# A change to a kernel

A Trainium2 kernel in raw Bass. Each change is traced through the code before it is run; then its result is given, and at the end why.

## The inputs

From the reference program:

~~~python
D_MODEL = 2048
BATCH = 1
SEQ = 256
DEPTH = 1
DEC_BATCH = 8
DEC_SEQ = 16
PAST_LEN = 128
CHUNK = 64
N_META = 16
D_CONV = D_MODEL // 2
CONV_W = 3
D_SSM = D_MODEL // 2
SSM_H = 16
SSM_G = D_SSM // SSM_H
SSM_P = 64
N_EGROUPS = 4
EXPERTS_PER_GROUP = 8
N_EXPERTS = N_EGROUPS * EXPERTS_PER_GROUP
TOP_K_IN_GROUP = 2
D_EXPERT = D_MODEL // 8
EPS = 1e-6
D_IN = 3 * D_CONV + D_SSM + 2 * D_MODEL
DT_MIN = 1e-3
DT_MAX = 1e-1
kernel_name = "gated_conv_s5_hmoe_stream_step"
_drawn_inputs = setup_inputs
def setup_inputs(seed: int = 0) -> dict:
    key = jax.random.key(seed)
    ks = jax.random.split(key, 32)
    f32 = jnp.float32
    nrm = lambda k, shape, scale: jax.random.normal(k, shape, f32) * scale
    n_idx = jnp.arange(SSM_P, dtype=f32)
    log_dt = jax.random.uniform(ks[9], (DEPTH, SSM_G), f32, math.log(DT_MIN), math.log(DT_MAX))
    return {
        "x_prompt": nrm(ks[0], (BATCH, SEQ, D_MODEL), 1.0),
        "x_sample": nrm(ks[1], (DEC_BATCH, DEC_SEQ, D_MODEL), 1.0),
        "state_conv": nrm(ks[2], (DEPTH, DEC_BATCH, CONV_W - 1, D_CONV), 1.0),
        "state_ssm_re": nrm(ks[3], (DEPTH, DEC_BATCH, SSM_G, SSM_P), 0.1),
        "state_ssm_im": nrm(ks[4], (DEPTH, DEC_BATCH, SSM_G, SSM_P), 0.1),
        "meta_tokens": nrm(ks[5], (N_META, D_MODEL), 1.0),
        "norm1": 1.0 + nrm(ks[6], (DEPTH, D_MODEL), 0.02),
        "w_in": nrm(ks[7], (DEPTH, D_MODEL, D_IN), D_MODEL ** -0.5),
        "conv_w": nrm(ks[8], (DEPTH, CONV_W, D_CONV), CONV_W ** -0.5),
        "lam_re": -0.5 + nrm(ks[10], (DEPTH, SSM_G, SSM_P), 0.01),
        "lam_im": math.pi * n_idx + nrm(ks[11], (DEPTH, SSM_G, SSM_P), 0.01),
        "log_dt": log_dt,
        "ssm_b_re": nrm(ks[12], (DEPTH, SSM_G, SSM_P, SSM_H), (2 * SSM_H) ** -0.5),
        "ssm_b_im": nrm(ks[13], (DEPTH, SSM_G, SSM_P, SSM_H), (2 * SSM_H) ** -0.5),
        "ssm_c_re": nrm(ks[14], (DEPTH, SSM_G, SSM_H, SSM_P), (2 * SSM_P) ** -0.5),
        "ssm_c_im": nrm(ks[15], (DEPTH, SSM_G, SSM_H, SSM_P), (2 * SSM_P) ** -0.5),
        "ssm_d": nrm(ks[16], (DEPTH, D_SSM), 1.0),
        "w_glu": nrm(ks[17], (DEPTH, D_SSM, D_SSM), D_SSM ** -0.5),
        "w_conv_out": nrm(ks[18], (DEPTH, D_CONV, D_MODEL), D_CONV ** -0.5),
        "w_ssm_out": nrm(ks[19], (DEPTH, D_SSM, D_MODEL), D_SSM ** -0.5),
        "w_o": nrm(ks[20], (DEPTH, D_MODEL, D_MODEL), D_MODEL ** -0.5),
        "norm2": 1.0 + nrm(ks[21], (DEPTH, D_MODEL), 0.02),
        "w_coarse": nrm(ks[22], (DEPTH, D_MODEL, N_EGROUPS), D_MODEL ** -0.5),
        "w_fine": nrm(ks[23], (DEPTH, D_MODEL, N_EXPERTS), D_MODEL ** -0.5),
        "w_gate": nrm(ks[24], (DEPTH, N_EXPERTS, D_MODEL, D_EXPERT), D_MODEL ** -0.5),
        "w_up": nrm(ks[25], (DEPTH, N_EXPERTS, D_MODEL, D_EXPERT), D_MODEL ** -0.5),
        "w_down": nrm(ks[26], (DEPTH, N_EXPERTS, D_EXPERT, D_MODEL), D_EXPERT ** -0.5),
        "final_norm": 1.0 + nrm(ks[27], (D_MODEL,), 0.02),
    }
def setup_inputs(seed=0):
    import zlib
    import numpy as np
    out = dict(_drawn_inputs(seed))
    spreads = {}
    factors = {}
    for name, (base, spread) in spreads.items():
        noise = np.random.default_rng([zlib.crc32(name.encode()), seed]).standard_normal(out[name].shape)
        drawn = base * np.exp(spread * noise) if base else spread * noise
        out[name] = __import__('jax').numpy.asarray(drawn.astype(out[name].dtype))
    for name, factor in factors.items():
        out[name] = (out[name] * factor).astype(out[name].dtype)
    return out
~~~

## The kernel

This version passes the check below. Parts that the changes do not touch are left out, as marked.

~~~python
from contextlib import ExitStack
import concourse.bass as bass
# ... lines 3 to 8 stand in the diff
ACT = mybir.ActivationFunctionType
AX = mybir.AxisListType
P = 128
L = 16
UW = 256
# ... lines 14 to 20 stand in the diff
PI = 3.141592653589793
PI_SAFE = 3.1415925
FAR = 1 << 20
def build(nc, ins, outs):
    (x_prompt, x_sample, state_conv, state_re, state_im, meta, norm1, w_in, conv_w, lam_re, lam_im, log_dt,
     b_re, b_im, c_re, c_im, ssm_d, w_glu, w_co, w_so, w_o, norm2, w_coarse, w_fine, w_gate, w_up, w_down,
     final_norm) = ins
    (y_prompt, y_sample, nconv_p, nre_p, nim_p, nconv_s, nre_s, nim_s) = outs
    D = w_in.shape[1]
    DH = w_glu.shape[1]
# ... lines 31 to 33 left out
    T = NCH * L
    KD, KH = D // P, DH // P
    NG, NP_, NH = b_re.shape[1], b_re.shape[2], b_re.shape[3]
    NST = NG * NP_ // P
    SPF = NST // KH
    NE = w_gate.shape[1]
    NEG = w_coarse.shape[2]
    EPG = NE // NEG
    NR = NEG + NE
    DE = w_gate.shape[3]
    Q = 4
    TQ = T // Q
    JQ = L // Q
    MORE = -(-T // C)
    NITEM = MORE * NE
# ... lines 49 to 52 left out
    with ctx:
        def sb(name, shape, dt=F32):
            return ctx.enter_context(nc.sbuf_tensor(name, shape, dt))
        def sem(name):
            return ctx.enter_context(nc.semaphore(name))
# ... lines 58 to 61 left out
        tab = dram("tab", (C * NITEM, 2), U32)
# ... lines 63 to 81 left out
        stat = sb("stat", [P, 8, Q])
        base = (nc.sbuf_base + 31) // 32 * 32
        end = nc.sbuf_usable_end
        def at(name, off, shape, dt=F32):
            n = 4
            for s in shape[1:]:
                n *= s
            assert base + off + n <= end, (name, base + off + n, end)
            return nc.alloc_sbuf_tensor_at(name, shape, dt, offset=base + off)
        UNIT = UK * UW
        UB = UNIT * 4
        TB = T * 4
# ... lines 94 to 141 left out
        a_h = a_t + Q * D * 4
        htok = at("htok", a_t, [P, Q, D])
        xt2 = at("xt2", a_h, [P, Q, D])
        assert a_h >= a_xs and a_h + Q * D * 4 <= a_bc + 2 * KH * P * 4
        a_w = a_h + Q * D * 4
        hT = at("hT", a_w, [P, 2, 2, T])
        g2b = at("g2b", a_w + 4 * TB, [P, D])
        a_k = a_w + 4 * TB + D * 4
        SQ1 = D * 3 // 4
        mjunk = at("mjunk", a_m, [P, SQ1])
        mraw_a = at("mraw_a", 6 * 2 * UB, [P, MRAW // 2, UNIT])
        mraw_b = at("mraw_b", a_h, [P, MRAW // 2, UNIT])
        mraw = [t[:, x, :] for t in (mraw_a, mraw_b) for x in range(MRAW // 2)]
        M_ORDER = (1, 2, 0, 3, 4, 5)
# ... lines 156 to 171 stand in the diff
        wk = at("wk", a_k + 1024, [P, 2, Q])
        flag = at("flag", a_k + 1024 + 64, [P, 1], I32)
        wr = at("wr", a_k + 1152, [P, KD, NR])
        xst = at("xst", a_k + 1152 + KD * NR * 4, [P, Q, UW])
        rt = lambda name, off, shape, dt=F32: at(name, a_spl + SPL * UB + off, shape, dt)
        lg = rt("lg", 0, [P, Q, NR])
        cpad = rt("cpad", 1024, [P, Q, 8])
        m8 = rt("m8", 1280, [P, Q, 8])
        i8 = rt("i8", 1536, [P, Q, 8], U32)
        lmask = rt("lmask", 1792, [P, Q, EPG, NEG])
        lfg = rt("lfg", 2816, [P, Q, EPG])
        v8 = rt("v8", 3072, [P, Q, 8])
        j8 = rt("j8", 3328, [P, Q, 8], U32)
# ... lines 185 to 216 stand in the diff
        idn = sem("idn")
        far_in = sem("far_in")
        tab_ok = sem("tab_ok")
# ... lines 220 to 222 left out
        a_in_ = sem("a_in_")
# ... lines 224 to 226 left out
        ptr = sem("ptr")
        ptr_read = sem("ptr_read")
# ... lines 229 to 237 stand in the diff
        loc = sem("loc")
        loc_done = sem("loc_done")
# ... lines 240 to 243 left out
        yw = sem("yw")
        gel_done = sem("gel_done")
# ... lines 246 to 253 stand in the diff
        hrow = [sem("hrow0"), sem("hrow1")]
        res_done, xst_done, wr_done, mg_done = sem("res_done"), sem("xst_done"), sem("wr_done"), sem("mg_done")
        ldx_done, bb_done, ctz, zl_done, f_sq = (sem("ldx_done"), sem("bb_done"), sem("ctz"), sem("zl_done"),
# ... lines 257 to 263 stand in the diff
        g_done = sem("g_done")
        v_done, v_out = sem("v_done"), sem("v_out")
        r_exp, r_arg = sem("r_exp"), sem("r_arg")
# ... lines 267 to 275 stand in the diff
        ix_done = sem("ix_done")
        xg_in = sem("xg_in")
        xg_tr = sem("xg_tr")
        xh_done, xl_done = sem("xh_done"), sem("xl_done")
        silu_done, am_done, a_tr, ah_done, al_done = (sem("silu_done"), sem("am_done"), sem("a_tr"),
                                                      sem("ah_done"), sem("al_done"))
        yo_done, yo_out = sem("yo_done"), sem("yo_out")
# ... lines 283 to 289 stand in the diff
        def ge(eng, s, v):
            if not (isinstance(v, int) and v <= 0):
                eng.wait_ge(s, v)
        class Own:
            def __init__(self, eng, s, start=0):
                self.eng, self.s, self.n, self.base = eng, s, 0, start
            def __call__(self, ins):
                ins.then_inc(self.s, 1)
                self.n += 1
                self.eng.wait_ge(self.s, self.base + self.n)
# ... lines 300 to 314 left out
        NH2, ND2 = KH // 2, KD // 2
# ... lines 316 to 334 left out
        def bcast(v, n):
            return v.rearrange("(a d) -> a d", a=1).to_broadcast([P, n])
# ... lines 337 to 341 left out
        def _(sp):
# ... lines 343 to 390 left out
            def mload(n, src, k):
                s = cursor[0] % MRAW
                cursor[0] += 1
                if isinstance(n, int) and n == 2:
                    sp.wait_ge(htr, ND2)
                    sp.wait_ge(h_ss, 2 * Q)
                if isinstance(n, int) and n == 3:
                    for q in range(Q):
                        sp.wait_ge(v_done, q + 1)
                        sp.dma_start(vbuf[q * TQ:(q + 1) * TQ, :], xt2[0:TQ, q, :]).then_inc(v_out, 16)
                    sp.wait_ge(v_out, 16 * Q)
# ... lines 402 to 422 left out
            load_d(6 * NE - 2, NE - 1)
            sp.wait_ge(yo_out, 16 * NE)
# ... lines 425 to 430 stand in the diff
                        n = e + (ps - 1) * NE
                        sp.wait_ge(o_ye, n + 1)
                        sp.dma_start(ogu[:, 0], w_gate_v[e]).then_inc(o_w, 16)
                        sp.dma_start(ogu[:, 1], w_up_v[e]).then_inc(o_w, 16)
# ... lines 435 to 441 stand in the diff
                for j in range(q * JQ, (q + 1) * JQ):
# ... lines 443 to 453 stand in the diff
        def _(act):
            for r0, src in ((0, norm1[0].rearrange("(k p) -> k p", p=P)),
# ... lines 456 to 464 left out
            def hi(n):
# ... lines 466 to 469 left out
                act.activation(spH[:, s, :], raw[:, s, :], ACT.Copy).then_inc(hi_done, 1)
# ... lines 471 to 476 left out
            def bu_prepare(ft, par):
                ge(act, bu_done, 8 * (ft - 1))
                act.activation(btc[:, par], BT[:, ft], ACT.Copy).then_inc(cpy_done, 1)
                act.activation(usc[:, par], xs[:, ft], ACT.Copy).then_inc(cpy_done, 1)
                ge(act, y_done, ft - 1)
                for half in range(2):
                    p0, c0 = 64 * half, NH * half
                    act.activation(ctc[p0:p0 + 64, par].rearrange("p c (s h) -> p c s h", h=32)[:, :, :, c0:c0 + NH],
                                   CT[p0:p0 + 64, ft], ACT.Copy).then_inc(cpy_done, 1)
            def bu_read_(ft, par):
                for s in range(SPF):
                    for c in range(2):
                        act.wait_ge(bu_done, ft * 8 + 2 * s + c + 1)
                        act.activation(st[:, par, :, c, s, :],
                                       PS[:, B_BU + (2 * s + c) % 3, 0:T].rearrange("p (j h) -> p j h", h=NCH),
                                       ACT.Copy).then_inc(bu_read, 1)
# ... lines 493 to 498 left out
            for q in range(Q):
# ... lines 500 to 502 left out
                act.activation(sq[0:TQ, :], xt[0:TQ, q, :], ACT.Square,
                               accum_out=stat[0:TQ, 0, q:q + 1]).then_inc(ss_done, 1)
# ... lines 505 to 599 left out
            act.dma_start(g2b[:, :], bcast(norm2[0], D)).then_inc(g2_in, 16)
            act.wait_ge(out_in, 16 * 10)
            act.wait_ge(xt2_in, 16 * 3 * L)
            def squares(x, c0, c1):
                for q in range(Q):
                    ge(act, h_ss, Q * x // 4 + q)
                    act.activation(mjunk[0:TQ, 0:c1 - c0], htok[0:TQ, q, c0:c1], ACT.Square,
                                   accum_out=stat[0:TQ, x, q:q + 1]).then_inc(h_ss, 1)
            def w_o_group(i, h, tail):
# ... lines 609 to 612 left out
                act.activation(xst[0:TQ], xt2[0:TQ, :, bass.ds(g * UW, UW)], ACT.Copy).then_inc(xst_done, 1)
# ... lines 614 to 618 left out
                act.activation(hT[:, h], PS[:, 2 * h:2 * h + 2, 0:T], ACT.Copy).then_inc(hT_done, 1)
# ... lines 620 to 630 left out
            act.wait_ge(h_rs, 1)
            act.activation(stat[0:TQ, 2, :], stat[0:TQ, 1, :], ACT.Sqrt).then_inc(a_in_, 1)
            act.wait_ge(rn_done, 1)
            act.wait_ge(g_done, ND2)
# ... lines 635 to 637 left out
            act.wait_ge(r_arg, 1)
            act.activation(cex[0:TQ], cex[0:TQ], ACT.Exp).then_inc(r_exp, 1)
            act.wait_ge(r_arg, 2)
            act.activation(rs[0:TQ, 3, :], rs[0:TQ, 2, :], ACT.Exp).then_inc(r_exp, 1)
            cursor = [0]
            def mhi_(n0, e, s, free=None):
                r = cursor[0] % MRAW
                cursor[0] += 1
                assert n0 % MRAW == r
                act.wait_ge(m_in[r], e * 16 + 16 * ((n0 - r) // MRAW + 1))
                if free is not None:
                    ge(act, *free)
                act.activation(mH[:, s, :], mraw[M_ORDER[r]], ACT.Copy).then_inc(mhi, 1)
# ... lines 651 to 662 stand in the diff
                ge(act, yo_out, e * 16)
                act.activation(yo[0:C, :].rearrange("p (n c) -> p n c", n=4), PS[0:C, 4:8, :],
                               ACT.Copy).then_inc(yo_done, 1)
            def silu(e):
                act.wait_ge(gu_full, e + 1)
                ge(act, am_done, e)
                act.activation(sg[0:C, :], PS[0:C, 0, 0:DE], ACT.Silu).then_inc(silu_done, 1)
            act.wait_ge(htr, ND2)
# ... lines 671 to 673 left out
            def body(e, first, second, last):
# ... lines 675 to 681 stand in the diff
                    y_out(e - 2)
# ... lines 683 to 703 left out
            with act.If(over > 0):
                act.nop().then_inc(o_ye, 1)
                with act.Fori(0, (MORE - 1) * NE) as n:
                    act.wait_ge(o_tr, n + 1)
                    act.activation(oxT[:, :, :].rearrange("p (b k) c -> p b (k c)", b=4), PS[:, 2:6, 0:4 * C],
                                   ACT.Copy).then_inc(o_tc, 1)
                    act.wait_ge(o_gu, n + 1)
                    act.activation(sg[0:C, :], PS[0:C, 0, 0:DE], ACT.Silu).then_inc(o_si, 1)
                    act.wait_ge(o_at, n + 1)
                    act.activation(oaT[:, :, :].rearrange("p k c -> p (k c)"), PS[:, 1, 0:2 * C],
                                   ACT.Copy).then_inc(o_ac, 1)
                    act.wait_ge(o_dn, n + 1)
                    act.activation(yo[0:C, :].rearrange("p (n c) -> p n c", n=4), PS[0:C, 4:8, :],
                                   ACT.Copy).then_inc(o_ye, 1)
            act.nop()
            for q in range(Q):
                act.wait_ge(f_add, q + 1)
                if q:
                    act.wait_ge(f_ss, q)
                act.activation(fsq[0:TQ, q % 2, :], htok[0:TQ, q, :], ACT.Square,
                               accum_out=stat[0:TQ, 4, q:q + 1]).then_inc(f_ss, 1)
                act.wait_ge(f_rs, q + 1)
                act.activation(stat[0:TQ, 6, q:q + 1], stat[0:TQ, 5, q:q + 1], ACT.Sqrt).then_inc(f_sq, 1)
        @block.tensor
        def _(pe):
# ... lines 729 to 862 left out
            def after(g, h, first, last=False):
# ... lines 864 to 870 left out
                for m in range(2):
                    for q in range(Q):
                        ins = pe.matmul(PS[0:TQ, 6, q * NR:(q + 1) * NR], hT[:, h, m, q * TQ:(q + 1) * TQ],
                                        wr[:, 2 * g + m, :], start=first and m == 0 and q == 0, stop=last and m == 1,
                                        skip_group_check=True)
                ins.then_inc(htr, 1)
            def w_o_group(i, h, first):
# ... lines 878 to 893 left out
                for m in range(2):
                    for q in range(Q):
                        ins = pe.matmul(PS[:, 2 * h + m, q * TQ:(q + 1) * TQ], xst[0:TQ, q, m * P:(m + 1) * P],
                                        ident[0:TQ, 0:TQ], start=False, stop=True, skip_group_check=True)
# ... lines 898 to 900 left out
            with pe.Fori(1, ND2 // 2) as i:
# ... lines 902 to 917 stand in the diff
                pe.wait_ge(xg_in, e * 16 + 16)
                for b in range(4):
                    ge(pe, xl_done, 4 * e + b - 1)
                    for k in range(4):
                        ins = pe.transpose(PS[:, 2 + b % 2, k * C:(k + 1) * C],
                                           xg[0:C, (4 * b + k) * P:(4 * b + k + 1) * P], ident[0:C, 0:C])
                    ins.then_inc(xg_tr, 1)
            def gate_up(e, n0):
                pe.wait_ge(xl_done, e * 4 + 4)
                ge(pe, am_done, e)
                for half in range(2):
# ... lines 929 to 935 stand in the diff
                    ins.then_inc(gu_full if half else gu_half, 1)
            def at_(e):
                pe.wait_ge(am_done, e + 1)
                ge(pe, al_done, e)
# ... lines 940 to 942 left out
            def down(e, n0):
                pe.wait_ge(al_done, e + 1)
                ge(pe, yo_done, e)
                pe.wait_ge(mlo, n0 + 2)
                for c in range(4):
# ... lines 948 to 954 stand in the diff
                if not first:
# ... lines 956 to 958 left out
                    xt_(e + 1)
# ... lines 960 to 965 stand in the diff
                body(e, 6 * e - 2, False, False)
# ... lines 967 to 997 left out
        def _(dve):
            slot = [0]
            def lo(n):
# ... lines 1001 to 1003 left out
                dve.tensor_tensor(spL[:, s, :], raw[:, s, :], spH[:, s, :].bitcast(F32),
                                  ALU.subtract).then_inc(lo_done, 1)
# ... lines 1006 to 1009 left out
            TT, TS = dve.tensor_tensor, dve.tensor_scalar
# ... lines 1011 to 1068 left out
            S = lambda i: sm[:, i, :]
# ... lines 1070 to 1114 left out
            kk = [S(16 + c).unsqueeze(2).to_broadcast([P, NST, NH]) for c in range(2)]
# ... lines 1116 to 1244 left out
            for g in range(NH2):
# ... lines 1246 to 1249 left out
                TT(tHL[:, 1, 2 * g:2 * g + 2, :], xs[:, 2 * g:2 * g + 2, :], tHL[:, 0, 2 * g:2 * g + 2, :].bitcast(F32),
                   ALU.subtract).then_inc(gl_done, 1)
# ... lines 1252 to 1254 left out
            dve.nop().then_inc(mg_done, 1)
            def merged_lo(c):
                dve.wait_ge(mh_done, c + 1)
                TT(uHL[:, 1, 4 * c:4 * c + 4, :], mrg[:, 4 * c:4 * c + 4, :], uHL[:, 0, 4 * c:4 * c + 4, :].bitcast(F32),
                   ALU.subtract).then_inc(ml_done, 1)
            def gb_so(i, last=False):
                for h in range(2):
# ... lines 1262 to 1271 left out
                    TT(mrg[:, bass.ds(2 * g, 2), :], mrg[:, bass.ds(2 * g, 2), :], tmp[:, :, :],
                       ALU.add).then_inc(mg_done, 1)
# ... lines 1274 to 1279 left out
            def rows_out(g):
                for m2 in range(2):
                    dve.wait_ge(hrow[m2], g + 1)
                    dve.tensor_copy(htok[0:TQ, :, bass.ds((2 * g + m2) * P, P)],
                                    PS[0:TQ, 4 + m2, :].rearrange("p (q c) -> p q c", q=Q)).then_inc(htk_done, 1)
# ... lines 1285 to 1296 left out
                w_o_group(i, 1, False, False)
            w_o_group(ND2 // 2 - 1, 0, False, False)
# ... lines 1299 to 1349 stand in the diff
                                           op0=ALU.is_ge, op1=ALU.add))
            R(dve.scalar_tensor_tensor(out=r(12, 14), in0=r(14, 16), scalar=-float(C), in1=r(12, 14),
                                       op0=ALU.mult, op1=ALU.add))
            R(dve.scalar_tensor_tensor(out=r(10, 12), in0=r(14, 16), scalar=float(NE), in1=r(10, 12),
                                       op0=ALU.mult, op1=ALU.add))
            R(dve.scalar_tensor_tensor(out=trow[t].rearrange("p q k -> p k q"), in0=r(12, 14), scalar=float(NITEM),
                                       in1=r(10, 12), op0=ALU.mult, op1=ALU.add))
            for kk in range(2):
# ... lines 1358 to 1363 stand in the diff
            R(TS(r(8), r(3), 1.0, None, ALU.add))
# ... lines 1365 to 1370 stand in the diff
                cursor[0] += 1
                dve.wait_ge(mhi, e * 6 + n0 + 1)
                TT(mL[:, s, :], mraw[M_ORDER[rr]], mH[:, s, :].bitcast(F32), ALU.subtract).then_inc(mlo, 1)
# ... lines 1374 to 1386 stand in the diff
                TT(act_[0:C, :], PS[0:C, 0, DE:2 * DE], sg[0:C, :], ALU.mult).then_inc(am_done, 1)
            for s in range(4):
# ... lines 1389 to 1412 left out
            with dve.If(over > 0):
                with dve.Fori(0, (MORE - 1) * NE) as n:
                    dve.wait_ge(o_si, n + 1)
                    TT(act_[0:C, :], PS[0:C, 0, DE:2 * DE], sg[0:C, :], ALU.mult).then_inc(o_am, 1)
# ... lines 1417 to 1426 stand in the diff
                dve.wait_ge(f_sq, q + 1)
                fc(dve.reciprocal(stat[t, 7, q:q + 1], stat[t, 6, q:q + 1]))
                if q == 0:
                    dve.wait_ge(fn_in, 16)
                dve.scalar_tensor_tensor(out=htok[t, q, :], in0=htok[t, q, :], scalar=stat[t, 7, q:q + 1],
                                         in1=fnb[t, :], op0=ALU.mult, op1=ALU.mult).then_inc(f_out, 1)
        @block.gpsimd
        def _(pool):
# ... lines 1435 to 1437 left out
            pool.affine_select(out=ident[:, :], in_=ident[:, :], compare_op=ALU.not_equal, fill=1.0, base=0,
                               pattern=[[-1, P]], channel_multiplier=1).then_inc(idn, 1)
            pool.memset(ctc[:, :, :, :], 0.0).then_inc(ctz, 1)
            pool.memset(farc[:, :], FAR).then_inc(far_in, 1)
            pool.wait_ge(far_in, 1)
            pool.dma_start(tab.rearrange("(s i) v -> s (i v)", i=NITEM), farc[0:C, :]).then_inc(tab_ok, 16)
# ... lines 1444 to 1451 left out
            with pool.Fori(0, KH // 2) as i:
                for par in range(2):
# ... lines 1454 to 1475 left out
                    pool.nop().then_inc(loc_done, 1)
            pool.wait_ge(g2_in, 16)
            for g in range(ND2):
                if g == ND2 - 1:
                    pool.wait_ge(res_done, ND2)
                    pool.memset(one[:, :], 1.0).then_inc(cst, 1)
                    pool.iota(iota_e[:, :], pattern=[[1, NE]], base=0, channel_multiplier=0,
# ... lines 1483 to 1489 stand in the diff
                pool.wait_ge(htk_done, 2 * g + 2)
# ... lines 1491 to 1511 stand in the diff
                                        in_offset=bass.IndirectOffsetOnAxis(ap=idg[0:C, 0:1], axis=0),
                                        bounds_check=T - 1, oob_is_err=False).then_inc(s, 16)
            def scatter(s):
                pool.nop().then_inc(pl, 1)
                pool.indirect_dma_start(out=ybuf[:, :],
                                        out_offset=bass.IndirectOffsetOnAxis(ap=ids[0:C, 1:2], axis=0),
                                        in_=yo[0:C, :], in_offset=None, bounds_check=2 * T - 1,
                                        oob_is_err=False).then_inc(s, 16)
            def gather_e(e):
                ge(pool, xg_in, e * 16)
                pool.tensor_copy(idg[0:C, :], slots[0:C, e, :]).then_inc(ix_done, 1)
                pool.wait_ge(ix_done, e + 1)
                ge(pool, xg_tr, e * 4)
                gather(xg_in)
            def scatter_e(e):
                ge(pool, yo_out, e * 16)
                pool.tensor_copy(ids[0:C, :], slots[0:C, e, :]).then_inc(pst, 1)
# ... lines 1529 to 1535 stand in the diff
                gather_e(e + 1)
# ... lines 1537 to 1556 left out
    ins = [nc.dram_tensor(n, inputs[n].shape, F32, kind="ExternalInput").ap() for n in _INS]
# ... lines 1558 to 1572 left out
~~~

## The check

Each version is built for the chip and then run in the instruction-level simulator with its race detector on. The run must end, and the outputs must be finite and agree with the reference within bounds. A version can fail by a data race, a semaphore race, a deadlock, NaN or inf, wrong values, a read of memory that it has not written, or a refusal by the build. The simulator fills memory that was never written with NaN and refuses most reads of bytes that still belong to an earlier tile.

## Change 1, to the kernel above

~~~diff
--- before.py
+++ after.py
@@ -3,6 +3,7 @@
 from concourse import mybir
 F32 = mybir.dt.float32
 F32R = mybir.dt.float32r
+BF16 = mybir.dt.bfloat16
 U32 = mybir.dt.uint32
 I32 = mybir.dt.int32
 ALU = mybir.AluOpType
@@ -14,7 +15,8 @@
 UK = 8
 RAW, SPL = 2, 2
 MRAW = 6
-C = 68
+C = 52
+CM = 68
 EPS = 1e-6
 TWO_PI_HI = 6.28125
 TWO_PI_LO = 0.0019353071795864769
@@ -156,16 +158,16 @@
         assert 13 * UB >= a_m and 15 * UB <= a_t
         mH = at("mH", 0, [P, 6, UNIT], F32R)
         mL = at("mL", 6 * UB, [P, 6, UNIT], F32R)
-        xTH = at("xTH", a_k + 1152, [P, KD, C], F32R)
-        xTL = at("xTL", a_k + 1152 + KD * C * 4, [P, KD, C], F32R)
-        xg = at("xg", a_h + 24576, [P, D])
+        xTH = at("xTH", a_k + 1152, [P, KD, CM], F32R)
+        xTL = at("xTL", a_k + 1152 + KD * CM * 4, [P, KD, CM], F32R)
+        xg = at("xg", a_w + 4 * TB, [P, D])
         assert 24576 + D * 4 <= Q * D * 4
-        yo = at("yo", a_w + 4 * TB, [P, D])
+        yo = at("yo", a_h + 24576, [P, D])
         a_r = a_w
         sg = at("sg", a_r, [P, DE])
         act_ = at("act_", a_r + 1024, [P, DE])
-        aTH = at("aTH", a_r + 2048, [P, 2, C], F32R)
-        aTL = at("aTL", a_r + 2048 + 1024, [P, 2, C], F32R)
+        aTH = at("aTH", a_r + 2048, [P, 2, CM], F32R)
+        aTL = at("aTL", a_r + 2048 + 1024, [P, 2, CM], F32R)
         slots = at("slots", a_k, [P, NE, 2], U32)
         idg = at("idg", a_k + 512, [P, 2], U32)
         ids = at("ids", a_k + 544, [P, 2], U32)
@@ -185,32 +187,35 @@
         oh4 = rt("oh4", 3584, [P, Q, NEG])
         rs = rt("rs", 4096, [P, 24, Q])
         ek = rt("ek", 5120, [P, 2, Q, NE])
-        esum = rt("esum", 6400, [P, Q, NE])
+        esum = rt("esum", 6400, [P, Q, NE], BF16)
         ep = rt("ep", 7168, [P, 2, Q, NE])
         trow = rt("trow", 8320, [P, Q, 2], U32)
         tval = rt("tval", 8448, [P, Q, 2, 2], U32)
         cex = rt("cex", 8704, [P, Q, NEG])
-        lst = rt("lst", 9216, [P, P])
-        one = rt("one", 9728, [P, P])
+        lst = rt("lst", 9216, [P, P], BF16)
+        one = rt("one", 9728, [P, P], BF16)
         iota_e = rt("iota_e", 10240, [P, NE])
         toki = rt("toki", 10368, [P, Q])
-        cnt = rt("cnt", 10496, [P, NE])
+        tk = rt("tk", 10432, [P, 2, 2, Q])
+        iota_c = rt("iota_c", 10560, [P, C])
+        oc = rt("oc", 10784, [P, 2, Q, C])
+        etok = rt("etok", 12512, [P, 2, Q, NE, 2])
+        efar = rt("efar", 14592, [P, NE * 2])
+        assert 14592 + NE * 8 <= SPL * UB
         ogu = at("ogu", 0, [P, 2, KD, DE])
         odn = at("odn", 2 * KD * DE * 4, [P, 2, D])
         oxT = at("oxT", a_m, [P, KD, C])
         oaT = at("oaT", a_m + KD * C * 4, [P, 2, C])
         oslots = at("oslots", a_m + KD * C * 4 + 2 * C * 4 + 64, [P, NITEM, 2], U32)
-        yk = at("yk", 0, [P, 2, 2, D])
-        fnb = at("fnb", 4 * D * 4, [P, D])
-        fsq = at("fsq", 5 * D * 4, [P, 2, D])
+        yk = at("yk", 0, [P, Q, 2, D])
+        fnb = at("fnb", 2 * Q * D * 4, [P, D])
+        fsq = at("fsq", (2 * Q + 1) * D * 4, [P, 2, D])
         PS = ctx.enter_context(nc.psum_tensor("PS", [P, 8, 512], F32))
         B_BU, B_Y, B_TR = 4, 6, 7
         raw_in = [sem(f"raw_in{s}") for s in range(RAW)]
         hi_done, lo_done, unit_used = sem("hi_done"), sem("lo_done"), sem("unit_used")
-        grp_done = sem("grp_done")
         dve_read = sem("dve_read")
         sig_done = sem("sig_done")
-        idt = sem("idt")
         x_in = [sem(f"x_in{q}") for q in range(Q)]
         prm_in, b_in, c_in, cv_in, wr_in = sem("prm_in"), sem("b_in"), sem("c_in"), sem("cv_in"), sem("wr_in")
         pl = sem("pl")
@@ -229,9 +234,7 @@
         a_mth = sem("a_mth")
         d_mth = sem("d_mth")
         s5_par = sem("s5_par")
-        z_done = sem("z_done")
         t_done, th_done, tl_done = sem("t_done"), sem("th_done"), sem("tl_done")
-        xs_done = sem("xs_done")
         cpy_done = sem("cpy_done")
         bu_done, bu_read = sem("bu_done"), sem("bu_read")
         cf_done = sem("cf_done")
@@ -246,8 +249,6 @@
         yh_done, yl_done = sem("yh_done"), sem("yl_done")
         gp_done, gh_done, gl_done = sem("gp_done"), sem("gh_done"), sem("gl_done")
         mh_done, ml_done = sem("mh_done"), sem("ml_done")
-        nst = sem("nst")
-        nst_read = sem("nst_read")
         out_in = sem("out_in")
         xt2_in = sem("xt2_in")
         hT_done, htr, htk_done = sem("hT_done"), sem("htr"), sem("htk_done")
@@ -257,7 +258,6 @@
                                                  sem("f_sq"))
         pst = sem("pst")
         xgz = sem("xgz")
-        lg_done = sem("lg_done")
         g2_in = sem("g2_in")
         h_ss, h_rs = sem("h_ss"), sem("h_rs")
         rn_done = sem("rn_done")
@@ -267,9 +267,12 @@
         rdc = sem("rdc")
         cst = sem("cst")
         es_done, pos_done = sem("es_done"), sem("pos_done")
+        oc_done, slp_done = sem("oc_done"), sem("slp_done")
+        sl_done = sem("sl_done")
         rt_done = sem("rt_done")
+        rg_done = sem("rg_done")
+        pad_done = sem("pad_done")
         sc_out = [sem(f"sc_out{n}") for n in range(8)]
-        sl_in = sem("sl_in")
         m_in = [sem(f"m_in{s}") for s in range(MRAW)]
         mhi, mlo = sem("mhi"), sem("mlo")
         gu_half, gu_full, dn_done = sem("gu_half"), sem("gu_full"), sem("dn_done")
@@ -283,7 +286,7 @@
         o_w, o_ix, o_x, o_tr, o_tc, o_gu, o_si, o_am, o_at, o_ac, o_dn, o_ye, o_y = [
             sem("ovf_" + n) for n in "w ix x tr tc gu si am at ac dn ye y".split()]
         osl_in = sem("osl_in")
-        yk_in = [sem("yk_in0"), sem("yk_in1")]
+        yk_in = [sem(f"yk_in{q}") for q in range(Q)]
         fn_in = sem("fn_in")
         f_ss, f_add, f_rs, f_out, f_st = sem("f_ss"), sem("f_add"), sem("f_rs"), sem("f_out"), sem("f_st")
         fch = sem("fch")
@@ -425,6 +428,8 @@
             sp.wait_ge(rt_done, 1)
             over = sp.value_load(flag[0:1, 0:1], min_val=0, max_val=1)
             with sp.If(over > 0):
+                for x in range(8):
+                    sp.wait_ge(sc_out[x], 16)
                 sp.dma_start(oslots[0:C, :, :], tab.rearrange("(s i) v -> s i v", i=NITEM)).then_inc(osl_in, 16)
                 for ps in range(1, MORE):
                     with sp.Fori(0, NE) as e:
@@ -435,7 +440,6 @@
                         sp.dma_start(odn[:, :, :], w_down_v[e]).then_inc(o_w, 16)
                 sp.wait_ge(o_y, 16 * (MORE - 1) * NE)
             sp.nop()
-            sp.dma_start(fnb[:, :], bcast(final_norm, D)).then_inc(fn_in, 16)
             yv = ybuf.rearrange("(t k) d -> t k d", k=2)
             def store(q):
                 sp.wait_ge(f_out, q + 1)
@@ -443,11 +447,11 @@
                     for p0, n, dst in rows_of(j, y_prompt[0], y_sample, None):
                         sp.dma_start(dst, htok[p0:p0 + n, q, :]).then_inc(f_st, 16)
             for q in range(Q):
-                ge(sp, f_add, q - 1)
-                sp.dma_start(yk[0:TQ, q % 2], yv[q * TQ:(q + 1) * TQ]).then_inc(yk_in[q % 2], 16)
-                if q:
-                    store(q - 1)
-            store(Q - 1)
+                sp.dma_start(yk[0:TQ, q], yv[q * TQ:(q + 1) * TQ]).then_inc(yk_in[q], 16)
+                if q == 0:
+                    sp.dma_start(fnb[:, :], bcast(final_norm, D)).then_inc(fn_in, 16)
+            for q in range(Q):
+                store(q)
             sp.wait_ge(f_st, 16 * 2 * L)
             sp.wait_ge(out_in, 16 * 10)
         @block.scalar
@@ -651,12 +655,13 @@
             def xh(e):
                 for b in range(4):
                     act.wait_ge(xg_tr, e * 4 + b + 1)
-                    act.activation(xTH[:, 4 * b:4 * b + 4, :].rearrange("p k c -> p (k c)"),
-                                   PS[:, 2 + b % 2, 0:4 * C], ACT.Copy).then_inc(xh_done, 1)
+                    act.activation(xTH[:, 4 * b:4 * b + 4, 0:C],
+                                   PS[:, 2 + b % 2, 0:4 * C].rearrange("p (k c) -> p k c", k=4),
+                                   ACT.Copy).then_inc(xh_done, 1)
             def ah(e):
                 act.wait_ge(a_tr, e + 1)
                 ge(act, dn_done, e)
-                act.activation(aTH[:, :, :].rearrange("p k c -> p (k c)"), PS[:, 1, 0:2 * C],
+                act.activation(aTH[:, :, 0:C], PS[:, 1, 0:2 * C].rearrange("p (k c) -> p k c", k=2),
                                ACT.Copy).then_inc(ah_done, 1)
             def y_out(e):
                 act.wait_ge(dn_done, e + 1)
@@ -675,7 +680,9 @@
                 if not first:
                     ah(e - 1)
                     if second:
-                        act.wait_ge(sl_in, 16)
+                        act.wait_ge(rg_done, 1)
+                        for x in range(8):
+                            act.wait_ge(sc_out[x], 16)
                     for h in range(2):
                         mhi_(2 + h, e, 4 + h, (dn_done, e - 1))
                 if not (first or second):
@@ -902,16 +909,21 @@
                 w_o_group(i, 0, False)
                 w_o_group(i, 1, False)
             after(ND2 - 1, 1, False, True)
-            pe.wait_ge(cst, 4)
+            pe.wait_ge(cst, 5)
             pe.wait_ge(es_done, 1)
+            for r in range(Q):
+                pe.matmul(PS[0:TQ, 7, (r + 1) * NE:(Q + 1) * NE], one[0:TQ, 0:TQ],
+                          esum[0:TQ, r, :].unsqueeze(1).to_broadcast([TQ, Q - r, NE]), start=r == 0,
+                          stop=r == Q - 1, skip_group_check=True)
             for q in range(Q):
-                for r in range(q + 1):
-                    pe.matmul(PS[0:TQ, 7, q * NE:(q + 1) * NE], lst[0:TQ, 0:TQ] if r == q else one[0:TQ, 0:TQ],
-                              esum[0:TQ, r, :], start=r == 0, stop=r == q)
-            for r in range(Q):
-                ins = pe.matmul(PS[0:TQ, 7, Q * NE:(Q + 1) * NE], one[0:TQ, 0:TQ], esum[0:TQ, r, :],
-                                start=r == 0, stop=r == Q - 1)
+                ins = pe.matmul(PS[0:TQ, 7, q * NE:(q + 1) * NE], lst[0:TQ, 0:TQ], esum[0:TQ, q, :], start=q == 0,
+                                stop=True, skip_group_check=True)
             ins.then_inc(pos_done, 1)
+            pe.wait_ge(oc_done, 1)
+            for m in range(2 * Q):
+                ins = pe.matmul(PS[0:C, 6, 0:2 * NE], oc[0:TQ, m // Q, m % Q, :],
+                                etok[0:TQ, m // Q, m % Q].rearrange("p e v -> p (e v)"), start=m == 0, stop=m == 2 * Q - 1)
+            ins.then_inc(slp_done, 1)
             MT = (mH, mL)
             XT, AT = (xTH, xTL), (aTH, aTL)
             def xt_(e):
@@ -929,7 +941,7 @@
                     pe.wait_ge(mlo, n0 + 2 * half + 2)
                     for k in range(UK):
                         for w, a in PASSES:
-                            ins = pe.matmul(PS[0:C, 0, 0:2 * DE], XT[a][:, half * UK + k, :],
+                            ins = pe.matmul(PS[0:CM, 0, 0:2 * DE], XT[a][:, half * UK + k, :],
                                             MT[w][:, 2 * half:2 * half + 2, k * DE:(k + 1) * DE],
                                             start=half == 0 and k == 0 and (w, a) == (0, 0),
                                             stop=half == 1 and k == UK - 1 and (w, a) == PASSES[-1])
@@ -948,7 +960,7 @@
                     for k in range(2):
                         for w, a in PASSES:
                             o = k * (D // 2) + (c % 2) * 512
-                            ins = pe.matmul(PS[0:C, 4 + c, :], AT[a][:, k, :], MT[w][:, 4 + c // 2, o:o + 512],
+                            ins = pe.matmul(PS[0:CM, 4 + c, :], AT[a][:, k, :], MT[w][:, 4 + c // 2, o:o + 512],
                                             start=k == 0 and (w, a) == (0, 0), stop=k == 1 and (w, a) == PASSES[-1])
                 ins.then_inc(dn_done, 1)
             def body(e, n0, first, last):
@@ -960,6 +972,7 @@
                 if not first:
                     down(e - 1, 6 * e + 2)
             xt_(0)
+            pe.wait_ge(pad_done, 4)
             body(0, 0, True, False)
             body(1, 4, False, False)
             with pe.Fori(2, NE - 1) as e:
@@ -1299,51 +1312,60 @@
             w_o_group(ND2 // 2 - 1, 1, False, True)
             rows_out(ND2 - 1)
             R = Own(dve, rdc)
-            dve.wait_ge(h_ss, 2 * Q)
-            R(TT(stat[0:TQ, 0, :], stat[0:TQ, 0, :], stat[0:TQ, 4, :], ALU.add))
-            TS(stat[0:TQ, 1, :], stat[0:TQ, 0, :], 1.0 / D, EPS, ALU.mult, ALU.add).then_inc(h_rs, 1)
-            dve.wait_ge(a_in_, Q + 1)
             t = slice(0, TQ)
             r = lambda a, b=None: rs[t, a, :] if b is None else rs[t, a:b, :]
             bc = lambda ap, n: ap.unsqueeze(2).to_broadcast([TQ, Q, n])
-            dve.reciprocal(stat[t, 3, :], stat[t, 2, :]).then_inc(rn_done, 1)
-            dve.wait_ge(rn_done, 1)
+            flat = lambda ap: ap.rearrange("p a q -> p (a q)")
+            dve.wait_ge(cst, 5)
+            for kk in range(2):
+                R(TS(tk[t, 0, kk, :], toki[t, :], 1.0, None, ALU.add))
+                R(TS(tk[t, 1, kk, :], toki[t, :], 2.0, 1.0 + kk, ALU.mult, ALU.add))
             dve.wait_ge(htr, ND2)
-            R(TT(lg[t], PS[t, 6, 0:Q * NR].rearrange("p (q n) -> p q n", q=Q), bc(stat[t, 3, :], NR), ALU.mult))
+            R(dve.tensor_copy(lg[t], PS[t, 6, 0:Q * NR].rearrange("p (q n) -> p q n", q=Q)))
             R(dve.tensor_reduce(r(0), lg[t, :, 0:NEG], AX.X, ALU.max))
-            TT(cex[t], lg[t, :, 0:NEG], bc(r(0), NEG), ALU.subtract).then_inc(r_arg, 1)
             R(dve.memset(cpad[t], -3.0e38))
             R(dve.tensor_copy(cpad[t, :, 0:NEG], lg[t, :, 0:NEG]))
             for q in range(Q):
                 R(dve.max(m8[t, q], cpad[t, q]))
             for q in range(Q):
                 R(dve.max_index(i8[t, q], m8[t, q], cpad[t, q]))
+            dve.wait_ge(h_ss, 2 * Q)
+            R(TT(stat[t, 0, :], stat[t, 0, :], stat[t, 4, :], ALU.add))
+            TS(stat[t, 1, :], stat[t, 0, :], 1.0 / D, EPS, ALU.mult, ALU.add).then_inc(h_rs, 1)
             R(dve.tensor_copy(r(1), i8[t, :, 0]))
-            dve.wait_ge(cst, 4)
             iot = lambda n: iota_e[t, 0:n].unsqueeze(1).to_broadcast([TQ, Q, n])
             R(TT(oh4[t], iot(NEG), bc(r(1), NEG), ALU.is_equal))
             R(TT(lmask[t], lg[t, :, NEG:].rearrange("p q (g e) -> p q e g", g=NEG),
                  oh4[t].unsqueeze(2).to_broadcast([TQ, Q, EPG, NEG]), ALU.mult))
             R(dve.tensor_reduce(lfg[t], lmask[t], AX.X, ALU.add))
+            dve.wait_ge(a_in_, Q + 1)
+            dve.reciprocal(stat[t, 3, :], stat[t, 2, :]).then_inc(rn_done, 1)
             for q in range(Q):
                 R(dve.max(v8[t, q], lfg[t, q]))
-            TT(r(2), v8[t, :, 1], v8[t, :, 0], ALU.subtract).then_inc(r_arg, 1)
             for q in range(Q):
                 R(dve.max_index(j8[t, q], v8[t, q], lfg[t, q]))
-            R(dve.tensor_copy(r(4), j8[t, :, 0]))
-            R(dve.tensor_copy(r(5), j8[t, :, 1]))
-            for kk in range(2):
-                R(dve.scalar_tensor_tensor(out=r(10 + kk), in0=r(1), scalar=float(EPG), in1=r(4 + kk),
-                                           op0=ALU.mult, op1=ALU.add))
-                R(TT(ek[t, kk], iot(NE), bc(r(10 + kk), NE), ALU.is_equal))
+            R(dve.tensor_copy(r(4, 6), j8[t, :, 0:2].rearrange("p q k -> p k q")))
+            R(dve.scalar_tensor_tensor(out=r(10, 12), in0=r(1).unsqueeze(1).to_broadcast([TQ, 2, Q]),
+                                       scalar=float(EPG), in1=r(4, 6), op0=ALU.mult, op1=ALU.add))
+            R(TT(ek[t].rearrange("p k q e -> p (k q) e"), iota_e[t, :].unsqueeze(1).to_broadcast([TQ, 2 * Q, NE]),
+                 flat(r(10, 12)).unsqueeze(2).to_broadcast([TQ, 2 * Q, NE]), ALU.is_equal))
             TT(esum[t], ek[t, 0], ek[t, 1], ALU.add).then_inc(es_done, 1)
+            for v in range(2):
+                R(TT(etok[t, :, :, :, v].rearrange("p k q e -> p (k q) e"), ek[t].rearrange("p k q e -> p (k q) e"),
+                     flat(tk[t, v]).unsqueeze(2).to_broadcast([TQ, 2 * Q, NE]), ALU.mult))
             dve.wait_ge(pos_done, 1)
             pos = PS[t, 7, 0:Q * NE].rearrange("p (q e) -> p q e", q=Q)
             for kk in range(2):
                 R(TT(ep[t, kk], pos, ek[t, kk], ALU.mult))
-                R(dve.tensor_reduce(r(12 + kk), ep[t, kk], AX.X, ALU.add))
+            R(dve.tensor_reduce(flat(r(12, 14)), ep[t].rearrange("p k q e -> p (k q) e"), AX.X, ALU.add))
+            TT(oc[t].rearrange("p k q c -> p (k q) c"), iota_c[t, :].unsqueeze(1).to_broadcast([TQ, 2 * Q, C]),
+               flat(r(12, 14)).unsqueeze(2).to_broadcast([TQ, 2 * Q, C]), ALU.is_equal).then_inc(oc_done, 1)
             R(dve.tensor_reduce(rs[t, 18, 0:1], PS[t, 7, Q * NE:(Q + 1) * NE], AX.X, ALU.max))
             R(TS(flag[t, :], rs[t, 18, 0:1], float(C), None, ALU.is_gt))
+            dve.wait_ge(slp_done, 1)
+            R(TS(efar[0:C, :], PS[0:C, 6, 0:2 * NE], 0.0, float(FAR + 1), ALU.is_equal, ALU.mult))
+            dve.scalar_tensor_tensor(out=slots[0:C, :, :].rearrange("p e v -> p (e v)"), in0=PS[0:C, 6, 0:2 * NE],
+                                     scalar=-1.0, in1=efar[0:C, :], op0=ALU.add, op1=ALU.add).then_inc(sl_done, 1)
             R(dve.memset(r(14, 16), 0.0))
             for mm in range(1, MORE):
                 R(dve.scalar_tensor_tensor(out=r(14, 16), in0=r(12, 14), scalar=float(C * mm), in1=r(14, 16),
@@ -1358,6 +1380,10 @@
                 R(dve.tensor_copy(tval[t, :, kk, 0], toki[t, :]))
                 R(TS(tval[t, :, kk, 1], toki[t, :], 2.0, float(kk), ALU.mult, ALU.add))
             dve.nop().then_inc(rt_done, 1)
+            R(TT(cex[t], lg[t, :, 0:NEG], bc(r(0), NEG), ALU.subtract))
+            TT(cex[t], cex[t], bc(stat[t, 3, :], NEG), ALU.mult).then_inc(r_arg, 1)
+            R(TT(r(2), v8[t, :, 1], v8[t, :, 0], ALU.subtract))
+            TT(r(2), r(2), stat[t, 3, :], ALU.mult).then_inc(r_arg, 1)
             dve.wait_ge(r_exp, 2)
             R(dve.tensor_reduce(r(6), cex[t], AX.X, ALU.add))
             R(dve.reciprocal(r(7), r(6)))
@@ -1365,6 +1391,7 @@
             R(dve.reciprocal(r(9), r(8)))
             R(TT(wk[t, 0, :], r(9), r(7), ALU.mult))
             R(TT(wk[t, 1, :], wk[t, 0, :], r(3), ALU.mult))
+            dve.nop().then_inc(rg_done, 1)
             cursor = [0]
             def mlo_(n0, e, s):
                 rr = cursor[0] % MRAW
@@ -1374,13 +1401,12 @@
             def xl(e):
                 for b in range(4):
                     dve.wait_ge(xh_done, e * 4 + b + 1)
-                    TT(xTL[:, 4 * b:4 * b + 4, :].rearrange("p k c -> p (k c)"), PS[:, 2 + b % 2, 0:4 * C],
-                       xTH[:, 4 * b:4 * b + 4, :].rearrange("p k c -> p (k c)").bitcast(F32),
-                       ALU.subtract).then_inc(xl_done, 1)
+                    TT(xTL[:, 4 * b:4 * b + 4, 0:C], PS[:, 2 + b % 2, 0:4 * C].rearrange("p (k c) -> p k c", k=4),
+                       xTH[:, 4 * b:4 * b + 4, 0:C].bitcast(F32), ALU.subtract).then_inc(xl_done, 1)
             def al(e):
                 dve.wait_ge(ah_done, e + 1)
-                TT(aTL[:, :, :].rearrange("p k c -> p (k c)"), PS[:, 1, 0:2 * C],
-                   aTH[:, :, :].rearrange("p k c -> p (k c)").bitcast(F32), ALU.subtract).then_inc(al_done, 1)
+                TT(aTL[:, :, 0:C], PS[:, 1, 0:2 * C].rearrange("p (k c) -> p k c", k=2),
+                   aTH[:, :, 0:C].bitcast(F32), ALU.subtract).then_inc(al_done, 1)
             def am(e):
                 dve.wait_ge(silu_done, e + 1)
                 ge(dve, a_tr, e)
@@ -1417,10 +1443,10 @@
             dve.nop()
             fc = Own(dve, fch)
             for q in range(Q):
-                dve.wait_ge(yk_in[q % 2], 16 * (q // 2 + 1))
-                fc(dve.scalar_tensor_tensor(out=htok[t, q, :], in0=yk[t, q % 2, 0, :], scalar=wk[t, 0, q:q + 1],
+                dve.wait_ge(yk_in[q], 16)
+                fc(dve.scalar_tensor_tensor(out=htok[t, q, :], in0=yk[t, q, 0, :], scalar=wk[t, 0, q:q + 1],
                                             in1=htok[t, q, :], op0=ALU.mult, op1=ALU.add))
-                dve.scalar_tensor_tensor(out=htok[t, q, :], in0=yk[t, q % 2, 1, :], scalar=wk[t, 1, q:q + 1],
+                dve.scalar_tensor_tensor(out=htok[t, q, :], in0=yk[t, q, 1, :], scalar=wk[t, 1, q:q + 1],
                                          in1=htok[t, q, :], op0=ALU.mult, op1=ALU.add).then_inc(f_add, 1)
                 dve.wait_ge(f_ss, q + 1)
                 TS(stat[t, 5, q:q + 1], stat[t, 4, q:q + 1], 1.0 / D, EPS, ALU.mult, ALU.add).then_inc(f_rs, 1)
@@ -1483,7 +1509,9 @@
                               allow_small_or_imprecise_dtypes=True).then_inc(cst, 1)
                     pool.iota(toki[:, :], pattern=[[TQ, Q]], base=0, channel_multiplier=1,
                               allow_small_or_imprecise_dtypes=True).then_inc(cst, 1)
-                    pool.wait_ge(cst, 3)
+                    pool.iota(iota_c[:, :], pattern=[[1, C]], base=0, channel_multiplier=0,
+                              allow_small_or_imprecise_dtypes=True).then_inc(cst, 1)
+                    pool.wait_ge(cst, 4)
                     pool.affine_select(out=lst[:, :], in_=one[:, :], compare_op=ALU.is_gt, fill=0.0, base=0,
                                        pattern=[[1, P]], channel_multiplier=-1).then_inc(cst, 1)
                 c = slice(g * UW, (g + 1) * UW)
@@ -1491,21 +1519,11 @@
                 pool.wait_ge(xst_done, g + 1)
                 TT(xt2[0:TQ, :, c], htok[0:TQ, :, c], g2b[0:TQ, c].unsqueeze(1).to_broadcast([TQ, Q, UW]),
                    ALU.mult).then_inc(g_done, 1)
-            pool.wait_ge(tab_ok, 16)
-            pool.wait_ge(rt_done, 1)
-            for q in range(Q):
-                for kk in range(2):
-                    pool.indirect_dma_start(
-                        out=tab[:, :], out_offset=bass.IndirectOffsetOnAxis(ap=trow[0:TQ, q, kk:kk + 1], axis=0),
-                        in_=tval[0:TQ, q, kk, :], in_offset=None, bounds_check=C * NITEM - 1,
-                        oob_is_err=False).then_inc(sc_out[2 * q + kk], 16)
-            pool.wait_ge(v_out, 16 * Q)
+            pool.wait_ge(htr, ND2)
+            for x in (xTH, xTL, aTH, aTL):
+                pool.memset(x[:, :, C:], 0.0).then_inc(pad_done, 1)
+            pool.wait_ge(g_done, ND2)
             pool.memset(xg[:, :], 0.0).then_inc(xgz, 1)
-            pool.wait_ge(xgz, 1)
-            for x in range(8):
-                pool.wait_ge(sc_out[x], 16)
-            pool.dma_start(slots[0:C, :, :], tab.rearrange("(s i) v -> s i v", i=NITEM)[:, 0:NE, :]).then_inc(sl_in, 16)
-            pool.wait_ge(sl_in, 16)
             def gather(s):
                 pool.nop().then_inc(pl, 1)
                 pool.indirect_dma_start(out=xg[0:C, :], out_offset=None, in_=vbuf[:, :],
@@ -1529,7 +1547,18 @@
                 pool.wait_ge(pst, e + 1)
                 pool.wait_ge(yo_done, e + 1)
                 scatter(yo_out)
+            pool.wait_ge(xgz, 1)
+            pool.wait_ge(sl_done, 1)
+            pool.wait_ge(v_out, 16 * Q)
             gather_e(0)
+            pool.wait_ge(tab_ok, 16)
+            pool.wait_ge(rt_done, 1)
+            for q in range(Q):
+                for kk in range(2):
+                    pool.indirect_dma_start(
+                        out=tab[:, :], out_offset=bass.IndirectOffsetOnAxis(ap=trow[0:TQ, q, kk:kk + 1], axis=0),
+                        in_=tval[0:TQ, q, kk, :], in_offset=None, bounds_check=C * NITEM - 1,
+                        oob_is_err=False).then_inc(sc_out[2 * q + kk], 16)
             gather_e(1)
             gather_e(2)
             with pool.Fori(2, NE - 1) as e:
~~~

### Trace

1. The diff, hunk by hunk:
 - BF16 name; C 68→52, CM=68 as operand width.
 - xTH/xTL/aTH/aTL get CM columns; xg and yo swap places.
 - Router tiles: esum/lst/one become BF16; tk, iota_c, oc, etok, efar are new. yk gets Q slots; fnb and fsq move.
 - Semaphores: some removed; oc_done, slp_done, sl_done, rg_done, pad_done and yk_in[q] added.
 - SP: sc_out waits before the oslots load; four yk loads at once, fnb load after the first.
 - ACT: xh and ah write 0:C; body 1 waits on rg_done and sc_out.
 - PE: new prefix-count matmuls in bank 7, slot-table matmuls in bank 6, a pad_done wait, CM-wide gate/up and down.
 - DVE: router reordered; slots built from PSUM; gate weights after rt_done.
 - Pool: iota_c, pad memsets, xg memset, table scatter moved after gather_e(0).

2. Does the new tile layout collide? UB = 8*256*4 = 8192, so the region is 16384 bytes. toki 10368..10384, tk 10432..10496, iota_c 10560..10768, oc 10784+1664=12448, etok 12512+2048=14560, efar 14592+256=14848. No overlap. yk takes 65536 bytes, fnb ends at 73728, fsq at 90112, below 12*UB=98304. SP issues the yk loads after `sp.wait_ge(yo_out, 16 * NE)`. That closes on the printed lines.

3. The xg/yo swap. xg now lies on g2b, whose last readers are the Pool multiplies; `pool.wait_ge(g_done, ND2)` precedes the memset, and `pool.wait_ge(xgz, 1)` precedes the gather. yo lies on xt2's last 8192 bytes; mraw_b ends at 3*8192=24576. `pool.wait_ge(v_out, 16 * Q)` stands before gather_e(0), and every down and y_out depends on that gather. Closed.

4. Who writes columns 52..67 of the widened operands? The four memsets count pad_done to 4, and `pe.wait_ge(pad_done, 4)` precedes body(0). xTH covers wr and xst, aTH covers hT; PE reads of these end with the last htr increment, and the memsets wait on `htr, ND2`. Closed.

5. Constants: one, iota_e, toki, iota_c raise cst to 4, lst to 5. Pool waits for 4 before affine_select; PE and DVE wait for 5. 0/1 values are exact in BF16. The counts agree.

6. The prefix counts in bank 7, with NE=32. For TQ, the old C=68 and new C=52 do not matter; the four quarters do. The r loop writes `PS[0:TQ, 7, (r + 1) * NE:(Q + 1) * NE]`:
 - r=0: columns 32..159, start=True; each block holds E0, the column sums of esum[0].
 - r=1: columns 64..159, start=False, adds E1.
 - r=2: columns 96..159 adds E2.
 - r=3: columns 128..159 adds E3.
 So block q holds the sum over earlier quarters, and block 4 the total. Block 0 is unwritten by this loop.

7. Then the q loop, with `start=q == 0`. At q=0 the output is columns 0..31 and start is true. Does that start touch only those 32 columns? The Trainium skill's PSUM page states that such a matmul clears the written-bits over the whole 2 KiB bank on every quadrant written, leaving the data. The same output partitions 0:TQ are used in both loops, so the bits of columns 32..159 are cleared as well.
 - q=1: columns 32..63, start=False, bits clear: overwrite. E0 is lost; only lst·esum[1] remains.
 - q=2: columns 64..95: E0+E1 lost.
 - q=3: columns 96..127: E0+E1+E2 lost.
 Block 4 is not written again and keeps the right total.

8. Could a narrower clear apply? The router-logit code in `after` starts only at the first m=0, q=0 matmul over 36 columns of bank 6, and relies on the other columns having clear bits. This matches the bank-wide clear. Program order among matmuls gives no escape, since they complete in order. `skip_group_check=True` removes the group objection, not the clear.

9. What follows? `pos` now restarts at zero in every quarter. Take an expert chosen by one token in quarter 0 and one in quarter 1, each first in its quarter: both get position 0. oc is a one-hot of position, and the slot matmul sums over all eight (k, q) pairs, so the entry is (t0+1)+(t1+1)-1. For tokens 5 and 105 this is 111, not 5 or 105. The second column likewise sums 2t+1+k values, giving a wrong output row. About 800/32 = 25 assignments per expert spread over four quarters make such clashes certain.

10. What does the run meet? Gather indices above T-1 and scatter indices above 2T-1 are skipped by bounds_check with oob_is_err=False, so no access fault follows. The scatter leaves many rows of ybuf without a write: two assignments share one entry, so at most one row is written. The overflow pass does not mend this: its table gets the same small positions, and it processes only rows for positions of C or more. SP then loads all ybuf rows with `sp.dma_start(yk[0:TQ, q], yv[...])`. The printed lines write ybuf only by scatter; any zeroing would be in left-out lines, and the earlier scheme wrote every row. Unwritten rows hold NaN, which these `yk` loads read.

11. Remaining places. oc and etok: oc_done is raised by a later DVE instruction than the etok writes, which R waits for; lg has read bank 6 before the slot matmul. An empty slot gives 0, efar = FAR+1, slots = FAR. `pool.wait_ge(sl_done, 1)` precedes the gather. The rs[3] and cex writes are paired with r_arg and r_exp. ACT orders its writes of `mH` slots 4 and 5 after rg_done. tab collisions between quarters give duplicate rows across eight unordered scatters, which is possible as a race, but those scatters were unordered among themselves before as well.

12. Weighing: the certain fault is the second start in bank 7, which erases the prefix sums for quarters 1 to 3. Its effect is merged slots and expert-output rows that nobody writes. The first visible symptom is forecast as NaN from those ybuf rows; had ybuf been zeroed out of sight, it would be finite wrong values. A race on tab ranks below as only possible.

Verdict before the run: it produces NaN or inf (chance of passing: 4 in 100).

### Result

The version was refused by the build.

~~~text
AssertionError: memset: ap has dtype dt.float32r, which MEMSET cannot write (the compiler back end fails NEFF generation with NCC_IXCG864, an ISA check); memset a float32 bitcast of the access pattern instead, ap.bitcast(dt.float32), which fills it with the constant's float32 bits (a float32r matmul truncates the low 12 mantissa bits of whatever the tile holds)
  line 1599, in kernel: names = program(nc, arrays)
  line 1591, in program: build(nc, ins, outs)
  line 1459, in build: @block.gpsimd
  line 1524, in _: pool.memset(x[:, :, C:], 0.0).then_inc(pad_done, 1)
~~~

## Trying a fix

The build stops at line 1524, `pool.memset(x[:, :, C:], 0.0).then_inc(pad_done, 1)`: the access pattern is float32r, a dtype that MEMSET cannot write. The loop there runs over `xTH, xTL, aTH, aTL`, and the diff declares all four with F32R. The first pass through the loop is enough for the refusal, and each of the other three would meet it too. The change set it off by adding this loop to fill columns C to CM-1. Step 4 of the trace followed its order and count but not its dtype. The repair must still write those zeros, with a float32 view as destination. The bitcast keeps bytes and shape, as both dtypes have 4 bytes, and 0.0 has no mantissa bits to truncate. The loop is the only place to mend: the other printed memsets are not on these tiles, and `xg` is F32.

~~~diff
--- before.py
+++ after.py
@@ -1522,5 +1522,5 @@
             pool.wait_ge(htr, ND2)
             for x in (xTH, xTL, aTH, aTL):
-                pool.memset(x[:, :, C:], 0.0).then_inc(pad_done, 1)
+                pool.memset(x[:, :, C:].bitcast(F32), 0.0).then_inc(pad_done, 1)
             pool.wait_ge(g_done, ND2)
             pool.memset(xg[:, :], 0.0).then_inc(xgz, 1)
~~~

All four memsets now write float32, and `pad_done` still counts to 4, so this refusal should go. No space or count changes. A second fault was hidden behind it: in bank 7 the matmul with `start=q == 0` clears the written-bits that the `r` loop set, so quarters 1 to 3 overwrite their prefix sums. Slots then merge, and NaN or wrong values are expected. A pass is unlikely. Chance of passing: 5 in 100.

The patched version failed with a data race.

~~~text
RaceCondition: Single-core race (core 0)
WRITE(tab) without proper synchronization with prior op WRITE(tab) that updates sc_out1 to 16, but this WRITE only waited on sc_out1 >= 0. Both are SDMA packets (numbered per (queue, engine) ring, over the whole run, in the order their producers registered them): prior is packet #15 on SWDGE queue 0 (qPoolDynamic) engine 0; current is packet #16 on SWDGE queue 0 (qPoolDynamic) engine 1: different SDMA engines of one queue, and nothing but a waited semaphore orders packets across engines. Remedy: wait the earlier DMA's semaphore before issuing the later one, or keep every packet of one destinat [cut]
[cut]
~~~

### A second try, on top of the first

The first cause was right: the memset refusal is gone, and a fault that it hid now shows. The message names two writes to `tab`: the prior one raises `sc_out1`, the scatter for q=0, kk=1; the current one has not waited for it. The rest is cut. Distinct positions per expert would give distinct `trow` values. They repeat because `start=q == 0` clears the written-bits of all of bank 7, as steps 7 and 9 found. The matmuls for q=1 to 3 then overwrite their prefix sums, so positions restart in each quarter and scatters likely meet on a row. The `r` loop already starts the bank, so the `q` loop needs no start: block 0 has clear bits and is overwritten, the others add. Waits between scatters would only hide the lost sums.

~~~diff
--- before.py
+++ after.py
@@ -917,5 +917,5 @@
                           stop=r == Q - 1, skip_group_check=True)
             for q in range(Q):
-                ins = pe.matmul(PS[0:TQ, 7, q * NE:(q + 1) * NE], lst[0:TQ, 0:TQ], esum[0:TQ, q, :], start=q == 0,
+                ins = pe.matmul(PS[0:TQ, 7, q * NE:(q + 1) * NE], lst[0:TQ, 0:TQ], esum[0:TQ, q, :], start=False,
                                 stop=True, skip_group_check=True)
             ins.then_inc(pos_done, 1)
~~~

Each position is now the strict count within its quarter plus the totals of the earlier quarters, so `trow` and the slots are unique and the scatters touch different rows. No semaphore or space changes. The remaining risk is a further fault in what has not yet run to its end: the padded operands, the swapped `xg` and `yo`, or the moved scatters against left-out lines. A pass is more likely than not. Chance of passing: 70 in 100.

The patched version passed the check.

The run passed with both hunks in place, and the race on `tab` went away when only `start=q == 0` was changed, which bears out the lost sums. The memset hunk's first run ended in that race. The patched version was not run on a chip. The patch cures both faults and gives up no overlap and no part of the change. Another place would be block 0's matmul, moved ahead of the `r` loop as the bank's only start.

## Why change 1 failed

The rule that decides the build comes from the builder's own message: MEMSET cannot write an access pattern of dtype float32r, and a slice keeps its tile's dtype. Before the change the printed code wrote these four tiles by copies and subtracts alone, over their full width, so no memset met them.

The second rule is in the Trainium skill's PSUM page: a matmul that starts a group clears the written-bits of the whole 2 KiB bank on the quadrants it writes, and a later matmul without a start overwrites where the bit is clear. The old code ran each block's matmuls to their end before the next block's start, so a cleared bit cost nothing there. Distinct positions then gave distinct rows of `tab`, and the eight scatters needed no order among themselves.

The trace in hindsight. Step 4 went wrong. It asked who writes the padding columns, counted `pad_done` to 4, checked the overlap with `wr`, `xst` and `hT`, and closed. It took `pool.memset(x[:, :, C:], 0.0)` as a legal instruction without looking at the operand's dtype. The printed declarations of all four tiles end in `F32R`, and the neighbouring DVE code shows that the name matters: `xTH[:, 4 * b:4 * b + 4, 0:C].bitcast(F32)` is how the same tile is handed to a subtract.

Steps 6 to 9 hold, and the patched version changes the start they name. Step 11 saw that the lost sums could give duplicate rows of `tab`, but set this aside because the scatters were unordered before as well; before, their rows were distinct. Step 12 then ranked the race below NaN. With the memset mended, the race was what the run reported, and the NaN of step 10 was never shown.

To carry over. When a change adds a memset over tiles declared `F32R`, check the dtype of the access pattern as well as its range and ordering: the builder refuses a float32r MEMSET, and a `bitcast(F32)` of the pattern mends it. When the sums of several column blocks in one PSUM bank and quadrant are open at once, let only the first matmul there start; a start for each block is safe where every block is finished before the next one starts. Follow a wrong position on to the rows that unordered scatters write.
